# A change to a kernel

A Trainium2 kernel in Tile. Each change is traced through the code before it is run; then its result is given, and at the end why.

## The inputs

From the reference program:

~~~python
D_MODEL = 1024
BATCH = 1
SEQ = 256
DEPTH = 1
RMS_EPS = 1e-6
NEG_INF = -1e30
S5_WIDTH = D_MODEL // 2
S5_GROUP = 16
S5_GROUPS = S5_WIDTH // S5_GROUP
S5_STATE = 64
N_Q_HEADS = 16
N_KV_HEADS = 4
HEAD_DIM = 64
Q_PER_KV = N_Q_HEADS // N_KV_HEADS
WINDOW = 128
ATTN_BLOCK = 128
N_BUCKETS = 32
MAX_DISTANCE = 128
PEER_HEADS = 8
PEER_KEY_DIM = 128
N_SUB_KEYS = 128
N_EXPERTS = N_SUB_KEYS * N_SUB_KEYS
PEER_TOPK = 16
PEER_TOKEN_BLOCK = 128
Q_WIDTH = N_Q_HEADS * HEAD_DIM
KV_WIDTH = N_KV_HEADS * HEAD_DIM
GATE_WIDTH = 2 * D_MODEL
IN_WIDTH = S5_WIDTH + Q_WIDTH + 2 * KV_WIDTH + GATE_WIDTH
DEPTH_2 = 2
NSA_HEADS = 8
NSA_KV_GROUPS = 2
NSA_HEAD_DIM = 64
NSA_BRANCHES = 3
CMP_BLOCK = 32
CMP_STRIDE = 16
CMP_HIDDEN = 256
SEL_BLOCK = 64
N_SELECT = 16
N_LOCAL = 2
WINDOW_2 = 512
NSA_Q_CHUNK = 64
MLA_HEADS = 8
MLA_NOPE_DIM = 64
MLA_ROPE_DIM = 32
MLA_V_DIM = 64
Q_LORA_RANK = 256
KV_LORA_RANK = 128
D_FF = 4 * D_MODEL
ROPE_THETA = 10000.0
NORM_EPS = 1e-6
def setup_inputs(seed=0):
    out = dict(first_inputs(seed))
    for name, value in second_inputs(seed + 1).items():
        if name != "x":
            out[name + "_2"] = value
    return out
def setup_inputs(seed=0):
    import zlib
    import numpy as np
    out = dict(_drawn_inputs(seed))
    spreads = {}
    factors = {'ln1_g': 5.991,
     'b_gate': 8.0,
     's5_lambda_re': 64.0,
     's5_lambda_im': 3.126,
     's5_log_step': 3.26,
     's5_b_re': 4.4,
     's5_b_im': 4.4,
     's5_c_re': 4.396,
     's5_c_im': 4.386,
     'q_norm_g': 8.0,
     'k_norm_g': 8.0,
     'rel_bias_table': 4.192,
     'attn_sinks': 3.594,
     'ln2_g': 8.0,
     'peer_w_query': 3.226,
     'peer_sub_keys': 3.242,
     'peer_u': 3.562,
     'peer_v': 3.293,
     'cmp_pos_k_2': 7.139,
     'mla_q_norm_2': 7.682,
     'mla_kv_norm_2': 3.202,
     'nsa_out_norm_2': 17.093,
     'mla_out_norm_2': 16.419,
     'mlp_norm_2': 2.875}
    for name, (base, spread) in spreads.items():
        noise = np.random.default_rng([zlib.crc32(name.encode()), seed]).standard_normal(out[name].shape)
        drawn = base * np.exp(spread * noise) if base else spread * noise
        out[name] = __import__('jax').numpy.asarray(drawn.astype(out[name].dtype))
    for name, factor in factors.items():
        out[name] = (out[name] * factor).astype(out[name].dtype)
    return out
~~~

## The kernel

This version passes the check below. Parts that the changes do not touch are left out, as marked.

~~~python
import numpy as np
from contextlib import ExitStack
import concourse.bass as bass
import concourse.tile as tile
from concourse import mybir
F32 = mybir.dt.float32
F32R = mybir.dt.float32r
F16 = mybir.dt.float16
U32 = mybir.dt.uint32
AF = mybir.ActivationFunctionType
OP = mybir.AluOpType
AX = mybir.AxisListType
PSUM = bass.MemoryType.PSUM
DRAM = bass.MemoryType.DRAM
T = 256
# ... lines 16 to 22 left out
PU = 'vg vg gv'
PU1 = 'vg'
# ... lines 25 to 27 left out
P2 = 'vg'
P3 = 'v vg'
P5 = 'vg'
N_S = 3
# ... lines 32 to 41 left out
CT = 'ss'
# ... lines 43 to 46 left out
TO = (0,2)
KO = (2,3)
HOLD = 2
NS = 9
TAIL = 2
B1 = 'vg'
B2 = 'v g'
# ... lines 54 to 60 stand in the diff
AT2 = 0
# ... lines 62 to 70 stand in the diff
EARLY = 1
PV = 'gv vg'
PF2 = 'v g'
class Stream:
    def __init__(self, tc, raw, parts, n_raw, n_parts):
        self.nc = tc.nc
        self.raw, self.parts = raw, parts
# ... lines 78 to 81 left out
    def add(self, ap, width, lo):
        self.pieces.append((ap, width, lo))
    def _loads(self, most=None):
        free = self.n_split
        for j in range(self.n_get, self.n_split):
            if self.pieces[j][2] is None:
                free = j
                break
        while self.n_load < min(len(self.pieces), free + (most or self.R)):
            ap, w, _ = self.pieces[self.n_load]
# ... lines 92 to 95 left out
    def _split(self):
# ... lines 97 to 103 left out
        if lo_eng is None:
# ... lines 105 to 109 left out
        for c in range(0, w, n):
            x = slice(c, c + n)
            nc.scalar.copy(hi[:, x], src[:, x])
            eng = nc.vector if lo_eng[c // n % len(lo_eng)] == "v" else nc.gpsimd
            eng.tensor_tensor(out=lo[:, x], in0=src[:, x], in1=hi[:, x].bitcast(F32), op=OP.subtract)
# ... lines 115 to 121 left out
    def get(self, hold=False):
        if not hold:
            self.run_ahead()
        r = self.hl.pop(self.n_get)
        self.n_get += 1
        return r
class Background:
# ... lines 129 to 131 left out
    def add(self, gen):
        self.q.append(gen)
# ... lines 134 to 143 left out
    def step(self, n=1):
        for _ in range(n):
            while self.q and not self._next(self.q[0]):
                pass
# ... lines 148 to 150 left out
class Banks:
    def __init__(self, pool, *banks):
        self.pool, self.banks, self.n = pool, banks, 0
    def tile(self, shape, dt, name, tag=None):
        b = self.banks[self.n % len(self.banks)]
        self.n += 1
        return self.pool.tile(shape, dt, name=name, tag=f"bank{b}", bufs=1)
# ... lines 158 to 164 left out
class Kernel:
    def __init__(self, tc, a, out):
        self.tc, self.nc, self.a, self.out = tc, tc.nc, a, out
    def mm3(self, ps, wh, wl, xh, xl, first, last):
        t = self.nc.tensor
        t.matmul(ps, wh, xh, start=first, stop=False)
        t.matmul(ps, wh, xl, start=False, stop=False)
        t.matmul(ps, wl, xh, start=False, stop=last)
# ... lines 173 to 184 stand in the diff
                step()
    def gemm_n(self, widths, kt, k_per, xh, xl, evict, step=None, hold=0):
        t = self.nc.tensor
        left = len(widths) * (kt // k_per)
        for b, n in enumerate(widths):
# ... lines 190 to 208 stand in the diff
            for i in range(2):
                for h in held:
                    mm(i, *h)
                evict(b, i, ps[i][:, :n])
    def gemm_acc(self, ks, lhs, ps, evict, start=True, tail=TAIL):
        t = self.nc.tensor
        held = []
        def mm(i, k, w, first, last, half=(0, 1)):
            xh, xl = lhs(k)
            ts = slice(128 * i, 128 * i + 128)
            for n in half:
                ns = slice(512 * n, 512 * n + 512)
                t.matmul(ps[i][n], xh[:, ts], w[0][:, ns], start=first, stop=False)
                t.matmul(ps[i][n], xh[:, ts], w[1][:, ns], start=False, stop=False)
                t.matmul(ps[i][n], xl[:, ts], w[0][:, ns], start=False, stop=last)
        for j, k in enumerate(ks):
            w = self.S.get(hold=len(held) > 0)
            if j < len(ks) - tail:
                for i in range(2):
                    mm(i, k, w, j == 0, j == len(ks) - 1)
            else:
                held.append((j, k, w))
        for i in range(2):
            for n in range(2):
                for j, k, w in held:
                    mm(i, k, w, j == 0, j == len(ks) - 1, (n,))
                evict(n, i, ps[i][n])
    def banks(self, *banks):
        return Banks(self.psum, *banks)
    def tokens(self):
        return [self.stay.tile([128, 8, T], F32R, name=n, tag=n) for n in ("xh", "xl")]
    def row_half(self):
        return self.stay.tile([128, 512], F32, name="xr", tag="xr", bufs=XR)
    def acc4(self, *banks):
        b = self.banks(*banks)
# ... lines 244 to 258 stand in the diff
        with self.tc.high_priority():
            if scale is None:
                nc.vector.tensor_tensor(out=hs, in0=ps, in1=hs, op=OP.add)
            else:
                nc.vector.scalar_tensor_tensor(hs, ps, scale, hs, op0=OP.mult, op1=OP.add)
            if sums:
# ... lines 265 to 270 stand in the diff
        for k0 in range(0, n, 4):
            m = min(4, n - k0)
            ps = tp.tile([128, 4, 128], F32, name="tp", tag="tp")
            for k in range(m):
                x = src[:, (k0 + k) * 128:(k0 + k + 1) * 128]
                if rev is None:
                    self.nc.tensor.transpose(ps[:, k], x, self.ident)
# ... lines 278 to 284 stand in the diff
                                     op0=OP.add, op1=OP.add)
        out = v[:, 1:2] if out is None else out
        self.power(out, v[:, 0:1])
        return out
    def norm_h(self, i, gain, xh, xl, tp):
        with self.tc.high_priority():
            self.scaled_t(i, gain, xh, xl, tp, self.rstd(i))
    def gained(self, i, gain, xh, xl, tp):
        with self.tc.high_priority():
            self.scaled_t(i, gain, xh, xl, tp, None)
    def scaled_t(self, i, gain, xh, xl, tp, r):
        for b in range(2):
            xr = self.row_half()
            ns = slice(512 * b, 512 * b + 512)
            x, g = self.h[:, i, ns], gain[:, ns]
            if r is not None:
                self.nc.vector.scalar_tensor_tensor(xr, x, r, g, op0=OP.mult, op1=OP.mult)
            else:
# ... lines 303 to 309 stand in the diff
        nc.vector.tensor_copy(x, self.rstd(i).to_broadcast([128, 128]))
        ps = tp.tile([128, 4, 128], F32, name="tp", tag="tp")
        nc.tensor.transpose(ps[:, 0], x, self.ident)
        nc.scalar.copy(out[:, 128 * i:128 * i + 128], ps[:, 0])
    def rms(self, x, gain, out):
        nc = self.nc
        n = x.shape[-1]
        v = self.small.tile([128, 4], F32, name="nx", tag="nx", bufs=4)
        nc.scalar.activation(out, x, AF.Square, accum_out=v[:, 0:1])
        nc.vector.tensor_scalar(v[:, 1:2], v[:, 0:1], 1.0 / n, 1e-6, op0=OP.mult, op1=OP.add)
        self.power(v[:, 2:3], v[:, 1:2])
        nc.vector.scalar_tensor_tensor(out, x, v[:, 2:3], gain, op0=OP.mult, op1=OP.mult)
    def next_gain(self, name):
        self.gain = self.bcast(self.const, self.a[name], D, "gain")
# ... lines 324 to 327 left out
    def build(self):
        tc, nc, a = self.tc, self.nc, self.a
        with ExitStack() as ctx:
            self.const = ctx.enter_context(tc.tile_pool(name="const", bufs=1))
# ... lines 332 to 334 left out
            self.stay = ctx.enter_context(tc.tile_pool(name="stay", bufs=1))
            self.psum = ctx.enter_context(tc.tile_pool(name="psum", bufs=1, space=PSUM))
            self.dram = ctx.enter_context(tc.tile_pool(name="dram", bufs=1, space=DRAM))
            self.S = Stream(tc, raw, parts, N_RAW, N_PARTS)
            self.plan()
            self.mhalf = self.const.tile([128, 1], F32, name="mhalf")
            nc.vector.memset(self.mhalf, -0.5)
# ... lines 342 to 351 left out
    def load_const(self, name, shape, pool=None, ap=None, tag=None):
        t = (pool or self.const).tile(shape, F32, name=name, tag=tag or name)
        self.nc.sync.dma_start(t, self.a[name] if ap is None else ap)
        return t
    def plan(self):
        S, a = self.S, self.a
        def add(name, lo, width=1024, first=0):
            w = a[name]
# ... lines 360 to 368 stand in the diff
        add("w_out", B3)
        add("peer_w_query", B4, first=FG)
        for i in range(128):
            p = (PU1 if i < NU1 else PU).split()
            S.add(a["peer_u"][i], 1024, p[i % len(p)])
        pv = a["peer_v"].rearrange("(p i) d -> p (i d)", i=128)
        for i in range(128):
            S.add(pv[:, i * 1024:(i + 1) * 1024], 1024, PV.split()[i % len(PV.split())])
        for l in range(2):
# ... lines 378 to 380 left out
            S.add(a[f"w_kv_up_{l}"], 1024, LK)
            add(f"w_in_q_{l}", P2)
            add(f"w_in_k_{l}", P3, 768)
            for n in "kv":
                add(f"cmp_w1_{n}_{l}", None)
# ... lines 386 to 388 left out
    def block1(self):
        tc, nc, a = self.tc, self.nc, self.a
        with ExitStack() as ctx:
            w = ctx.enter_context(tc.tile_pool(name="b1", bufs=1))
            b = self.banks
            self.acc, self.tp, self.sc, self.op = b(0, 1, 2), b(6, 7), b(3, 4), b(5)
# ... lines 395 to 397 left out
    def mixers(self, w):
        tc, nc, a, tp = self.tc, self.nc, self.a, self.tp
        if EARLY == 0:
            self.S.run_ahead()
        if EARLY == 1:
            self.S._loads(1)
        s5p = w.tile([128, 560], F32, name="s5p", tag="S", bufs=N_S)
# ... lines 405 to 409 left out
        oh = w.tile([33, 384], F32, name="oh", tag="P", bufs=2)
        nc.sync.dma_start(oh, a["bucket"])
        self.S.run_ahead()
        s5c = w.tile([128, 1028], F32, name="s5c")
        nc.sync.dma_start(s5c, a["s5p"][:, 560:1588])
        self.vecs = self.load_const("vecs", [128, 16])
# ... lines 416 to 439 stand in the diff
        nc.vector.tensor_scalar(hb, self.vecs, 0.5, None, op0=OP.mult)
        at = Background(tc)
        at.add(self.attn1(w, t))
        cnt = [0]
        def step():
            cnt[0] += 1
# ... lines 446 to 452 stand in the diff
        gl = [w.tile([128, 4, T], F32R, name=f"gl{n}", tag="bu", bufs=2) for n in range(2)]
        sb = w.tile([128, 4, T], F32, name="sb", tag="kd")
        def glu(m, ps):
            if m < 4:
                nc.scalar.activation(sb[:, m], ps, AF.Tanh, scale=0.5)
                return
            m -= 4
            z = w.tile([128, T], F32, name="z", tag="z", bufs=2)
            nc.vector.scalar_tensor_tensor(z, sb[:, m], 1.0, ps, op0=OP.add, op1=OP.mult)
            nc.scalar.activation(gl[0][:, m], z, AF.Copy, scale=0.5)
            nc.vector.scalar_tensor_tensor(gl[1][:, m], z, 0.5, gl[0][:, m].bitcast(F32), op0=OP.mult, op1=OP.subtract)
        self.gemm_t(4, 4, self.y[0], self.y[1], glu, step=lambda: at.step(AT2))
        self.gemm_t(4, 4, gl[0], gl[1], lambda m, ps: nc.vector.scalar_tensor_tensor(
            gates[:, m], gates[:, m], 1.0, ps, op0=OP.add, op1=OP.mult), step=lambda: at.step(AT3))
        at.drain()
        ah, al = self.tokens()
        for i in range(2):
            self.transposed_parts(t.o[:, i], i, ah, al, tp, self.rev)
        mh = w.tile([128, 8, T], F32R, name="mh", tag="bias")
        ml = w.tile([128, 8, T], F32R, name="ml", tag="qtok")
        def mix(m, ps):
# ... lines 474 to 476 left out
            nc.scalar.copy(mh[:, m], z)
            nc.gpsimd.tensor_tensor(out=ml[:, m], in0=z, in1=mh[:, m].bitcast(F32), op=OP.subtract)
        self.gemm_t(8, 8, ah, al, mix)
        return mh, ml
    def reduce_angle(self, w, r, ang, tmp):
# ... lines 482 to 484 left out
        c2 = float(np.float16(2 * np.pi - c1))
        c3 = 2 * np.pi - c1 - c2
        v.tensor_scalar(tmp, ang, float(1 / (2 * np.pi)), magic, op0=OP.mult, op1=OP.add)
        v.tensor_scalar(tmp, tmp, magic, None, op0=OP.subtract)
        for c, src in ((c1, ang), (c2, r), (c3, r)):
            v.scalar_tensor_tensor(r, tmp, -c, src, op0=OP.mult, op1=OP.add)
    def s5_tables(self, w, p, pc, nlist):
# ... lines 492 to 495 left out
        cre, cim = pc[:, 0:512], pc[:, 512:1024]
# ... lines 497 to 506 left out
        v.tensor_tensor(out=t0, in0=r, in1=th_hi.bitcast(F32), op=OP.subtract)
        n = 25
        big = w.tile([128, 5, 16, n], F32, name="bigang", tag="gates")
        ang, rr, kk, lo, sh = [big[:, i] for i in range(5)]
        nb = nlist.unsqueeze(1).to_broadcast([128, 16, n])
        v.tensor_tensor(out=ang, in0=th_hi.bitcast(F32).unsqueeze(2).to_broadcast([128, 16, n]), in1=nb, op=OP.mult)
        v.tensor_tensor(out=lo, in0=t0.unsqueeze(2).to_broadcast([128, 16, n]), in1=nb, op=OP.mult)
        flat = lambda x: x.rearrange("p a b -> p (a b)")
        self.reduce_angle(w, flat(rr), flat(ang), flat(kk))
# ... lines 516 to 524 left out
        yield
# ... lines 526 to 538 left out
        tt(t0, t0, t1, OP.subtract)
        tt(ci, t0, rden, OP.mult)
        bw = w.tile([128, 2, 16, 16], F32, name="bw", tag="P", bufs=2)
        bx = w.tile([128, 2, 16, 2, 16], F32, name="bx", tag="s5x", bufs=2)
        nc.gpsimd.memset(bx, 0.0)
        b3 = lambda x: x.rearrange("p (j c) -> p j c", c=16)
        crb = cr.unsqueeze(2).to_broadcast([128, 16, 16])
        cib = ci.unsqueeze(2).to_broadcast([128, 16, 16])
        for part, (x, z, op) in enumerate(((br, bi, OP.subtract), (bi, br, OP.add))):
            tt(bw[:, 0], b3(x), crb, OP.mult)
            tt(bw[:, 1], b3(z), cib, OP.mult)
            for g in range(2):
                q = slice(64 * g, 64 * g + 64)
                tt(bx[q, part, :, g], bw[q, 0], bw[q, 1], op)
        yield
        bb = self.bb = w.tile([128, 2, 4, 128], F32, name="bb")
        for part in range(2):
            ps = self.tp.tile([128, 4, 128], F32, name="tp", tag="tp")
            for t in range(4):
                nc.tensor.transpose(ps[:, t], bx[:, part, 4 * t:4 * t + 4].rearrange("p j g c -> p (j g c)"), self.ident)
            nc.scalar.copy(bb[:, part], ps)
        cn = self.cn = w.tile([128, 16, 32], F32, name="cn")
        c4 = lambda x: x.rearrange("p (j c) -> p j c", c=32)
        self.cre, self.cim = c4(cre), c4(cim)
        nc.gpsimd.tensor_scalar(cn, c4(cim), -1.0, None, op0=OP.mult)
    def s5_scan(self, w, p, uT):
        nc = self.nc
        v, g, s, te = nc.vector, nc.gpsimd, nc.scalar, nc.tensor
        dsk = p[:, 1024:1028]
        ec, es = self.ec, self.es
        for x in range(8):
            t, j0, n0 = x // 2, 2 * (x % 2), 2 * (x % 4)
            js = slice(2 * x, 2 * x + 2)
            tc, ts = [w.tile([128, 2, 8, 16], F32, name=n, tag=n, bufs=2) for n in ("tabc", "tabs")]
            t1, t2 = [w.tile([128, 2, 8, 16], F32, name=f"tt{n}", tag="z", bufs=2) for n in range(2)]
            e = [g if c == 'g' else v for c in TABE]
            fc, fs = [z[:, js, 0:16].unsqueeze(2).to_broadcast([128, 2, 8, 16]) for z in (ec, es)]
            gc, gs = [z[:, js, 16:24].unsqueeze(3).to_broadcast([128, 2, 8, 16]) for z in (ec, es)]
            e[0].tensor_tensor(out=tc, in0=fc, in1=gc, op=OP.mult)
            e[1].tensor_tensor(out=t1, in0=fs, in1=gs, op=OP.mult)
            e[2].tensor_tensor(out=tc, in0=tc, in1=t1, op=OP.subtract)
# ... lines 580 to 606 stand in the diff
                    v.tensor_tensor_scan(out=dst[:, j, 0], data0=mg(j), data1=src[:, j, 0], initial=0.0,
                                         op0=OP.mult, op1=OP.add)
            yield
            ini = w.tile([128, 6, 2], F32, name="ini", tag="ini", bufs=2)
            er, ei = re[:, :, 0, 127], im[:, :, 0, 127]
            c128, s128 = ec[:, js, 24], es[:, js, 24]
            v.tensor_tensor(out=ini[:, 0], in0=er, in1=c128, op=OP.mult)
            v.tensor_tensor(out=ini[:, 1], in0=ei, in1=s128, op=OP.mult)
            v.tensor_tensor(out=ini[:, 2], in0=er, in1=s128, op=OP.mult)
            v.tensor_tensor(out=ini[:, 3], in0=ei, in1=c128, op=OP.mult)
            v.tensor_tensor(out=ini[:, 4], in0=ini[:, 0], in1=ini[:, 1], op=OP.subtract)
            v.tensor_tensor(out=ini[:, 5], in0=ini[:, 2], in1=ini[:, 3], op=OP.add)
            for j in range(2):
                for src, dst, c in ((q1, re, 4), (q3, im, 5)):
# ... lines 621 to 639 stand in the diff
        y = self.y = [w.tile([128, 4, T], F32R, name=f"y{n}", tag="s5x", bufs=2) for n in range(2)]
        s.activation(uT, uT, AF.Gelu)
        s.copy(y[0], uT)
        v.tensor_tensor(out=y[1], in0=uT, in1=y[0].bitcast(F32), op=OP.subtract)
        yield
    def bias_vec(self, w, tab, oh):
        nc = self.nc
        ps = self.sc.tile([16, 384], F32, name="sc", tag="sc")
        nc.tensor.matmul(ps, tab, oh, start=True, stop=True)
# ... lines 649 to 653 left out
    def attn1_setup(self, w):
        nc, a = self.nc, self.a
        class Att:
            pass
        t = Att()
        bc = lambda name, n: w.tile([128, n], F32, name=name)
        t.gq, t.gk, t.sink = bc("gq", 64), bc("gk", 64), bc("sink", 16)
# ... lines 661 to 666 stand in the diff
        sq = w.tile([128, 2, 8, 64], F32, name="sq", tag="kd")
        t.sq = [sq[:, i] for i in range(2)]
        t.ss = w.tile([128, 2, 20], F32, name="ssq")
        t.r = w.tile([128, 2, 20], F32, name="rq")
        def evict(b, i, ps):
            p = ps.rearrange("p (h c) -> p h c", c=64)
            sq = t.sq[i]
            if b < 2:
                x = t.q[:, i, 8 * b:8 * b + 8]
                n, o = 8, t.ss[:, i, 8 * b:8 * b + 8]
                nc.scalar.copy(x, p)
            else:
                x = t.k[:, i]
# ... lines 680 to 686 stand in the diff
    def attn1(self, w, t):
        nc = self.nc
        v, g, s, te = nc.vector, nc.gpsimd, nc.scalar, nc.tensor
        kd = w.tile([128, 2, 4, 2, 64], F32, name="kd", tag="kd")
# ... lines 691 to 711 stand in the diff
            ps = self.tp.tile([128, 4, 128], F32, name="tp", tag="tp")
            for k in range(4):
                te.transpose(ps[:, k], kd[:, i, k].rearrange("p a b -> p (a b)"), self.ident)
            s.copy(kT[:, :, ts], ps)
            for b in range(2):
                ps = self.tp.tile([128, 4, 128], F32, name="tp", tag="tp")
                for k in range(4):
                    h = 8 * b + 2 * k
                    te.matmul(ps[:, k], t.q[:, i, h:h + 2].rearrange("p a b -> p (a b)"), self.rev, start=True, stop=True)
                (s.copy if b else v.tensor_copy)(qT[:, 4 * b:4 * b + 4, ts], ps)
            yield
# ... lines 723 to 728 left out
        def scores(u):
# ... lines 730 to 732 left out
            S = w.tile([128, 4, 256], F32, name="S", tag="S", bufs=N_S)
            st[u] = S
            for half in range(2):
                rows = slice(64 * half, 64 * half + 64)
                ps = self.sc.tile([128, 2, 256], F32, name="sc", tag="sc")
                for x in range(2):
                    h = 4 * kv + 2 * x + half
                    te.matmul(ps[:, x, :n], qT[rows, h // 2, i * 128:i * 128 + 128], kT[rows, kv, :n],
                              start=True, stop=True)
                for x in range(2):
                    h = 4 * kv + 2 * x + half
                    v.tensor_tensor_reduce(out=S[:, 2 * x + half, :n], in0=ps[:, x, :n], in1=self.bias[:, h, b0:],
                                           scale=1.0, scalar=-3e38, op0=OP.add, op1=OP.max,
                                           accum_out=t.nm[:, i, h:h + 1])
            hs = slice(4 * kv, 4 * kv + 4)
            v.scalar_tensor_tensor(t.nm[:, i, hs], t.nm[:, i, hs], -1.0, t.sink[:, hs], op0=OP.mult, op1=OP.min)
            for x in range(4):
                h = 4 * kv + x
                s.activation(S[:, x, :n], S[:, x, :n], AF.Exp, bias=t.nm[:, i, h:h + 1], scale=1.0,
                             accum_out=t.sum[:, i, h:h + 1])
        def transposes(u):
            i, kv = units[u]
            P = w.tile([128, 2, 4, 128], F32, name="P", tag="P", bufs=2)
            for c in range(i + 1):
                ps = self.tp.tile([128, 4, 128], F32, name="tp", tag="tp")
                for x in range(4):
                    te.transpose(ps[:, x], st[u][:, x, c * 128:c * 128 + 128], self.ident)
                (s.copy if PC[c] == 's' else v.tensor_copy)(P[:, c], ps)
            st[u] = P
        def values(u):
# ... lines 763 to 765 left out
            for x in range(4):
                for c in range(i + 1):
                    te.matmul(t.ops[:, 4 * (kv % 2) + x], st[u][:, c, x], t.v[:, c, kv], start=c == 0, stop=c == i)
            if kv % 2:
                b = kv // 2
                hs = slice(8 * b, 8 * b + 8)
# ... lines 772 to 776 left out
                v.tensor_tensor(out=t.o[:, i, 512 * b:512 * b + 512].rearrange("p (h c) -> p h c", c=64),
                                in0=t.ops, in1=d.unsqueeze(2).to_broadcast([128, 8, 64]), op=OP.mult)
        for u in range(len(units) + 3):
# ... lines 780 to 785 left out
            yield
    def peer(self):
        tc, nc, a = self.tc, self.nc, self.a
        v, g, s, te = nc.vector, nc.gpsimd, nc.scalar, nc.tensor
        self.bg = Background(tc, LATE)
        with ExitStack() as outer:
# ... lines 792 to 796 left out
            def scratch(shape, dt=F32):
                n = int(np.prod(shape[1:]))
# ... lines 799 to 802 left out
                if len(shape) == 2:
                    return x
                names = "abcd"[:len(shape) - 1]
                kw = {c: d for c, d in zip(names, shape[1:])}
                return x.rearrange(f"p ({' '.join(names)}) -> p {' '.join(names)}", **kw)
            with ExitStack() as ctx:
                w = ctx.enter_context(tc.tile_pool(name="pu", bufs=1))
                self.acc, tp, gp = self.banks(0, 1, 2), self.banks(7, 6), self.banks(3, 4)
                xh, xl = self.tokens()
                for i in range(2):
                    self.norm_h(i, self.gain, xh, xl, tp)
# ... lines 814 to 818 left out
                v.tensor_copy(io4, iota.unsqueeze(2).to_broadcast([128, 128, 4]))
                qT = scratch([128, 8, T])
                self.gemm_t(8, 8, xh, xl, lambda m, ps: s.copy(qT[:, m], ps))
                ids = [w.tile([128, T], F16, name=n) for n in ("i1", "i2", "gh", "gl")]
                self.bg.add(self.topk(w, tp, scratch, qT, sk, iota, ids))
                done = {"t": 0, "c": 0, "q": 0, "oh": {}}
                spare = self.const.tile([128, 4, 128, 4], F16, name="spare", tag="gain")
                def onehots(q):
                    ts = slice(4 * q, 4 * q + 4)
                    b = lambda x: x[:, ts].unsqueeze(1).to_broadcast([128, 128, 4])
                    oh = self.stay.tile([128, 2, 128, 4], F16, name="oh", tag="xr", bufs=XR)
# ... lines 830 to 835 left out
                def quad(q):
# ... lines 837 to 843 left out
                    for t in range(4):
                        te.matmul(ps[:, t], A[:, :, t], Bh[:, :, t], start=True, stop=False)
                        te.matmul(ps[:, t], A[:, :, t], Bl[:, :, t], start=False, stop=True)
# ... lines 847 to 854 left out
                def evict(m, ps):
                    t = done["t"]
                    if t:
                        tmp = w.tile([128, T], F32, name="gt", tag="gt", bufs=2)
                        s.activation(tmp[:, :t], ps[:, :t], AF.Gelu)
                        v.tensor_tensor(out=store[:, m, :t], in0=tmp[:, :t], in1=store[:, m, :t], op=OP.mult)
# ... lines 861 to 863 left out
                def step():
                    c = done["c"]
                    self.bg.step(STEP(c))
                    if c >= FIRST - 6:
                        self.bg.drain()
                    want = (T // 4 * (c - FIRST)) // (127 - FIRST)
                    while done["q"] < min(want, T // 4):
                        quad(done["q"])
                self.gemm_t(128, 8, xh, xl, evict, step=step)
                while done["q"] < T // 4:
                    quad(done["q"])
            with ExitStack() as ctx:
# ... lines 876 to 879 left out
                def split(c):
                    wh = w.tile([128, T], F32R, name="wh", tag="wh", bufs=3)
                    wl = w.tile([128, T], F32R, name="wl", tag="wl", bufs=3)
                    s.copy(wh, store[:, c])
                    v.tensor_tensor(out=wl, in0=store[:, c], in1=wh.bitcast(F32), op=OP.subtract)
                    parts[c] = wh, wl
# ... lines 886 to 893 left out
    def topk(self, w, tp, scratch, qT, sk, iota, ids):
        nc = self.nc
        v, g, s, te = nc.vector, nc.gpsimd, nc.scalar, nc.tensor
        sc = scratch([128, 2, 8, 128])
        vals, idx = scratch([128, 8, 2, 16]), scratch([128, 8, 2, 16], U32)
        rest = scratch([128, 2, 128])
        cand, crest = scratch([128, 2, 256]), scratch([128, 2, 256])
        best, pos = scratch([128, 8, 16]), scratch([128, 8, 16], U32)
        pu = scratch([128, 2, 128], U32)
# ... lines 903 to 907 left out
        v.tensor_copy(io16, iota[:, 0:16].unsqueeze(2).to_broadcast([128, 16, 8]))
# ... lines 909 to 917 left out
        for i in range(2):
            ts = slice(128 * i, 128 * i + 128)
            for hg in range(2):
                for k in range(2):
                    ps = tp.tile([128, 4, 128], F32, name="tp", tag="tp")
                    rows = slice(64 * k, 64 * k + 64)
                    for x in range(4):
                        h = 4 * hg + x
                        te.matmul(ps[:, x], qT[rows, h, ts], sk[rows, h], start=True, stop=True)
                    s.copy(sc[:, k, 4 * hg:4 * hg + 4], ps)
                yield
            for h in range(8):
                for k in range(2):
                    top16(sc[:, k, h], rest[:, k], vals[:, h, k], idx[:, h, k])
                    yield
                c = cand[:, h % 2]
                g.tensor_tensor(out=c.rearrange("p (a b) -> p a b", b=16),
                                in0=vals[:, h, 0].unsqueeze(2).to_broadcast([128, 16, 16]),
                                in1=vals[:, h, 1].unsqueeze(1).to_broadcast([128, 16, 16]), op=OP.add)
                top16(c, crest[:, h % 2], best[:, h], pos[:, h])
                yield
            v.tensor_copy(idf.rearrange("p k j h -> p h k j"), idx)
            p = pos.rearrange("p h k -> p (h k)")
            v.tensor_scalar(pu[:, 0], p, 4, None, op0=OP.logical_shift_right)
# ... lines 942 to 944 left out
            yield
            for k in range(2):
                v.tensor_tensor(out=eq, in0=pf[:, k].unsqueeze(1).to_broadcast([128, 16, 16, 8]),
                                in1=io16.unsqueeze(2).to_broadcast([128, 16, 16, 8]), op=OP.is_equal)
                v.tensor_tensor(out=eq, in0=eq, in1=idf[:, k].unsqueeze(2).to_broadcast([128, 16, 16, 8]), op=OP.mult)
                yield
# ... lines 951 to 953 left out
                yield
            e = e3[:, 2].rearrange("p (h s) -> p h s", s=16)
            v.tensor_tensor(out=e, in0=best, in1=best[:, :, 0:1].to_broadcast([128, 8, 16]), op=OP.subtract)
# ... lines 957 to 959 left out
            v.tensor_tensor(out=e, in0=e, in1=sm[:, 1].unsqueeze(2).to_broadcast([128, 8, 16]), op=OP.mult)
            yield
            ps = tp.tile([128, 4, 128], F32, name="tp", tag="tp")
            for k in range(3):
                te.transpose(ps[:, k], e3[:, k], self.ident)
            v.tensor_copy(ids[0][:, ts], ps[:, 0])
            v.tensor_copy(ids[1][:, ts], ps[:, 1])
            v.tensor_scalar(ids[2][:, ts], ps[:, 2], 1024.0, None, op0=OP.mult)
            v.scalar_tensor_tensor(ids[3][:, ts], ps[:, 2], 1024.0, ids[2][:, ts], op0=OP.mult, op1=OP.subtract)
            yield
# ... lines 970 to 972 left out
    def rope(self, w, x, dim, tab, outs):
        nc = self.nc
        h, n = dim // 2, x.shape[1]
# ... lines 976 to 979 left out
        b = lambda k: tab[:, k].unsqueeze(1).unsqueeze(1).to_broadcast([128, n, 2, h])
        nc.vector.tensor_tensor(out=xc, in0=x4, in1=b(0), op=OP.mult)
        nc.vector.tensor_tensor(out=xs, in0=x4, in1=b(1), op=OP.mult)
        for e, o in zip((nc.vector, nc.gpsimd), outs):
            e.tensor_tensor(out=o[:, :, 0:h], in0=xc[:, :, 0], in1=xs[:, :, 1], op=OP.subtract)
# ... lines 985 to 990 left out
    def attention2(self, l):
        tc, nc, a = self.tc, self.nc, self.a
        v, g, s, te = nc.vector, nc.gpsimd, nc.scalar, nc.tensor
        with ExitStack() as ctx:
            w = ctx.enter_context(tc.tile_pool(name=f"l{l}", bufs=1))
            self.acc, tp, sc, op = [self.banks(*b) for b in (((0, 1, 2), (4, 5), (6, 7), (3,)),
                                                             ((6, 7, 3), (5, 4), (0, 1), (2,)))[l]]
            xh, xl = self.tokens()
# ... lines 999 to 1001 left out
            for i in range(2):
                self.gained(i, self.gain, xh, xl, tp)
# ... lines 1004 to 1012 left out
            kd = w.tile([128, 2, 6, 2, 64], F32, name="kd")
# ... lines 1014 to 1020 left out
            def latents(b, i, ps):
# ... lines 1022 to 1024 left out
                self.rope(w, ps[:, 408:440].unsqueeze(1), 32, rope_b[:, i], [pe])
                g.tensor_copy(mk[:, i, :, 64:96], pe.to_broadcast([128, 8, 32]))
                self.rms(ccq[:, i, 0:256], g_lat[:, 0:256], cxr[i][:, 0:256])
                self.rms(ccq[:, i, 256:384], g_lat[:, 256:384], cxr[i][:, 256:384])
            def vals(b, i, ps):
# ... lines 1030 to 1032 left out
                s.activation(vd[:, i], p[:, 4:6].unsqueeze(2).to_broadcast([128, 2, 2, 64]), AF.Copy, scale=r)
            def keys(b, i, ps):
                self.rope(w, ps.rearrange("p (n d) -> p n d", d=64), 64, rope_a[:, i],
                          [kd[:, i, :, 0], kd[:, i, :, 1]])
            def queries(b, i, ps):
                self.rope(w, ps.rearrange("p (n d) -> p n d", d=64), 64, rope_a[:, i], [qt[:, i]])
            def q_up(b, i, ps):
                p = ps.rearrange("p (n d) -> p n d", d=96)
                hs = slice(4 * b, 4 * b + 4)
                s.copy(mq[:, i, hs, 0:64], p[:, :, 0:64])
                self.rope(w, p[:, :, 64:96], 32, self.rope_b[:, i], [mq[:, i, hs, 64:96]])
            def kv_up(b, i, ps):
                p = ps.rearrange("p (n d) -> p n d", d=128)
                hs = slice(4 * b, 4 * b + 4)
                s.copy(mk[:, i, hs, 0:64], p[:, :, 0:64])
                s.copy(mv[:, i, hs], p[:, :, 64:128])
            ch = w.tile([128, 3, T], F32R, name="ch")
            cl = w.tile([128, 3, T], F32R, name="cl")
            self.gemm_n([440], 8, 2, xh, xl, latents)
            self.gemm_n([384], 8, 2, xh, xl, vals)
# ... lines 1053 to 1055 left out
            w2 = {n: misc[:, 328 + 256 * j:584 + 256 * j].rearrange("p (h d c) -> p h d c", h=2, d=2)
                  for j, n in enumerate("kv")}
            pos = {n: misc[:, 840 + 16 * j:856 + 16 * j] for j, n in enumerate("kv")}
# ... lines 1059 to 1061 left out
            for i in range(2):
                self.transposed_parts(cxr[i], i, ch, cl, tp)
            self.gemm_n([384, 384], 2, 2, ch[:, 0:2], cl[:, 0:2], q_up)
            wh, wl = self.S.get()
            for i in range(2):
                x1, x2 = [c[:, 2, 128 * i:128 * i + 128] for c in (ch, cl)]
                for b in range(2):
                    ps = self.acc.tile([128, 512], F32, name="acc", tag="acc")
                    n = slice(512 * b, 512 * b + 512)
                    te.matmul(ps, x1, wh[:, n], start=True, stop=False)
                    te.matmul(ps, x1, wl[:, n], start=False, stop=False)
                    te.matmul(ps, x2, wh[:, n], start=False, stop=True)
# ... lines 1074 to 1079 left out
            halves = (slice(0, 64), slice(64, 128))
# ... lines 1081 to 1083 left out
            def mla_t(i, b, n):
                src, dst = ((mq, mT[:, 0]), (mk, mT[:, 1]))[n]
                ps = tp.tile([128, 4, 128], F32, name="tp", tag="tp")
                for k in range(4):
                    te.transpose(ps[0:96, k], src[:, i, 4 * b + k], self.ident)
                (s.copy if MT[n] == 's' else v.tensor_copy)(dst[0:96, 4 * b:4 * b + 4, 128 * i:128 * i + 128], ps[0:96])
            def cmp_t(i):
                ts = slice(128 * i, 128 * i + 128)
                ps = tp.tile([128, 4, 128], F32, name="tp", tag="tp")
# ... lines 1093 to 1101 left out
                ps = tp.tile([128, 4, 128], F32, name="tp", tag="tp")
# ... lines 1103 to 1107 left out
                ps = tp.tile([128, 4, 128], F32, name="tp", tag="tp")
# ... lines 1109 to 1113 left out
            sums = w.tile([128, 24, 2], F32, name="sums")
# ... lines 1115 to 1138 left out
                ps = tp.tile([128, 2, 32], F32, name="tp", tag="tp")
# ... lines 1140 to 1162 left out
            def cmp_branch(i):
                ts = slice(128 * i, 128 * i + 128)
                S = w.tile([128, 8, 16], F32, name="Sc", tag="Sc", bufs=2)
# ... lines 1166 to 1180 left out
                ps = tp.tile([128, 128], F32, name="tp", tag="tp")
# ... lines 1182 to 1192 left out
            def scores(u):
                br, i, b = u
                n = 128 * (i + 1)
                S = w.tile([128, 4, 256], F32, name="S", tag="S", bufs=3)
                st[u] = S
                ts = slice(128 * i, 128 * i + 128)
                for x in range(2):
                    ps = sc.tile([128, 2, 256], F32, name="sc", tag="sc")
# ... lines 1201 to 1218 left out
                    ps = tp.tile([128, 4, 128], F32, name="tp", tag="tp")
# ... lines 1220 to 1317 left out
    def mlp(self, l):
        tc, nc = self.tc, self.nc
        v, s = nc.vector, nc.scalar
        with ExitStack() as ctx:
# ... lines 1322 to 1324 left out
            with ExitStack() as c1:
                self.acc, tp = (self.banks(6, 7, 3), self.banks(4, 5)) if l == 0 else (self.banks(0, 1, 2), self.banks(5, 4))
                xh, xl = self.tokens()
                row = w.tile([128, T], F32, name="row")
# ... lines 1329 to 1335 left out
                def evict(m, ps):
# ... lines 1337 to 1479 left out
~~~

## The check

Each version is built for the chip and then run in the instruction-level simulator with its race detector on. The run must end, and the outputs must be finite and agree with the reference within bounds. A version can fail by a data race, a semaphore race, a deadlock, NaN or inf, wrong values, a read of memory that it has not written, or a refusal by the build. The simulator fills memory that was never written with NaN and refuses most reads of bytes that still belong to an earlier tile. Tile gives a tile its slot at its first write; tiles of one tag take their slots in the order in which the code first writes them, while other ready work may be reordered; a deadlock over slots is found when the kernel is built. The race detector takes semaphore waits and drains, with what follows from them, as order. Queue order serves between TensorE's matmuls and transposes, except in the row-tile case below; on another engine it does not order a compute instruction's write after an earlier compute instruction's read, whatever the distance. It also counts as data races, when nothing orders them, two engines on one PSUM bank and 32-partition quadrant, reads included; two matmuls from different row tiles of one tiling mode into one bank and quadrant; and two Pool instructions in which different Q7 cores both read or both write the same 16 partitions, the cores being counted from each operand's start partition. A wait on an engine's compute instruction covers its earlier compute instructions. Most reads of SBUF or PSUM bytes last written under another tensor's name are refused, padding included.

## Change 1, to the kernel above

~~~diff
--- before.py
+++ after.py
@@ -54,7 +54,6 @@
 B3 = 'v g'
 B4 = 'v g'
 TABE = 'vvvvg'
-ROTE = 'gvgvvgv'
 PC = 'vs'
 AT0 = 2
 AT1 = 1
@@ -62,9 +61,6 @@
 AT3 = 0
 Q1 = 2
 Q2 = 2
-A1 = 'v vg'
-A2 = 'v'
-A3 = 'g v'
 A4 = 'g'
 CUT = 2
 XR = 4
@@ -173,12 +169,13 @@
     def gemm_t(self, n_sub, kt, xh, xl, evict, m_per=None, pool=None, step=None):
         m_per = m_per or 8 // kt
         for s in range(n_sub):
-            wh, wl = self.S.get()
-            wh = wh.rearrange("p (k m c) -> p k m c", k=kt, c=128)
-            wl = wl.rearrange("p (k m c) -> p k m c", k=kt, c=128)
+            wh, wl = [x and x.rearrange("p (k m c) -> p k m c", k=kt, c=128) for x in self.S.get()]
             for m in range(m_per):
                 ps = self.acc.tile([128, T], F32, name="acc", tag="acc")
                 for k in range(kt):
+                    if wl is None:
+                        self.nc.tensor.matmul(ps, wh[:, k, m], xh[:, k], start=k == 0, stop=k == kt - 1)
+                        continue
                     self.mm3(ps, wh[:, k, m], wl[:, k, m], xh[:, k], xl[:, k], k == 0, k == kt - 1)
                 evict(s * m_per + m, ps)
             if step:
@@ -190,19 +187,24 @@
             ps = [self.acc.tile([128, 512], F32, name="acc", tag="acc") for _ in range(2)]
             held = []
             def mm(i, k, wh, wl):
-                x1, x2 = xh[:, k, i * 128:(i + 1) * 128], xl[:, k, i * 128:(i + 1) * 128]
-                o = ps[i][:, :n]
+                ts = slice(i * 128, (i + 1) * 128)
+                o, x1 = ps[i][:, :n], xh[:, k, ts]
+                if wl is None:
+                    t.matmul(o, x1, wh, start=k == 0, stop=k == kt - 1)
+                    return
+                x2 = xl[:, k, ts]
                 t.matmul(o, x1, wh, start=k == 0, stop=False)
                 t.matmul(o, x1, wl, start=False, stop=False)
                 t.matmul(o, x2, wh, start=False, stop=k == kt - 1)
             for k0 in range(0, kt, k_per):
-                wh, wl = [x.rearrange("p (k c) -> p k c", c=n) for x in self.S.get(hold=len(held) > 0)]
+                w = [x and x.rearrange("p (k c) -> p k c", c=n) for x in self.S.get(hold=len(held) > 0)]
                 for kk in range(k_per):
+                    wk = [x and x[:, kk] for x in w]
                     if left <= hold:
-                        held.append((k0 + kk, wh[:, kk], wl[:, kk]))
+                        held.append((k0 + kk, *wk))
                         continue
                     for i in range(2):
-                        mm(i, k0 + kk, wh[:, kk], wl[:, kk])
+                        mm(i, k0 + kk, *wk)
                 left -= 1
                 if step:
                     step()
@@ -244,15 +246,6 @@
         return [[b.tile([128, 512], F32, name="acc4") for n in range(2)] for i in range(2)]
     def power(self, out, v):
         self.nc.gpsimd.tensor_tensor(out=out, in0=v, in1=self.mhalf, op=OP.pow)
-    def rsqrt(self, w, y, x):
-        v = self.nc.vector
-        tmp = w.tile(list(x.shape), F32, name="newton")
-        v.tensor_scalar(y.bitcast(U32), x.bitcast(U32), 1, None, op0=OP.logical_shift_right)
-        v.tensor_scalar(y.bitcast(U32), y.bitcast(U32), -1.0, float(0x5f3759df), op0=OP.mult, op1=OP.add)
-        for _ in range(4):
-            v.tensor_tensor(out=tmp, in0=y, in1=y, op=OP.mult)
-            v.scalar_tensor_tensor(tmp, tmp, -0.5, x, op0=OP.mult, op1=OP.mult)
-            v.scalar_tensor_tensor(y, tmp, 1.5, y, op0=OP.add, op1=OP.mult)
     def residual(self, b, i, ps, sums=True, scale=None):
         nc = self.nc
         hs = self.h[:, i, b * 512:(b + 1) * 512]
@@ -265,6 +258,8 @@
                 nc.scalar.activation(ps, hs, AF.Square, scale=1.0 / 32, accum_out=self.hss[:, i, b:b + 1])
     def split_t(self, ps, xh, xl):
         self.nc.scalar.copy(xh, ps)
+        if xl is None:
+            return
         self.nc.vector.tensor_tensor(out=xl, in0=ps, in1=xh.bitcast(F32), op=OP.subtract)
     def transposed_parts(self, src, i, xh, xl, tp, rev=None):
         n = src.shape[-1] // 128
@@ -278,7 +273,7 @@
                 else:
                     self.nc.tensor.matmul(ps[:, k], x, rev, start=True, stop=True)
             ts = slice(128 * i, 128 * i + 128)
-            self.split_t(ps[:, :m], xh[:, k0:k0 + m, ts], xl[:, k0:k0 + m, ts])
+            self.split_t(ps[:, :m], xh[:, k0:k0 + m, ts], xl and xl[:, k0:k0 + m, ts])
     def rstd(self, i, out=None):
         v = self.small.tile([128, 2], F32, name="nv", tag="nv", bufs=4)
         self.nc.vector.tensor_scalar(v[:, 0:1], self.hss[:, i, 0:1], self.hss[:, i, 1:2], 1e-6,
@@ -303,7 +298,7 @@
                 e = self.nc.gpsimd if XG[2 * i + b] == 'g' else self.nc.vector
                 e.tensor_tensor(out=xr, in0=x, in1=g, op=OP.mult)
             ks = slice(4 * b, 4 * b + 4)
-            self.transposed_parts(xr, i, xh[:, ks], xl[:, ks], tp)
+            self.transposed_parts(xr, i, xh[:, ks], xl and xl[:, ks], tp)
     def rstd_row(self, out, i, tp, work):
         nc = self.nc
         x = work.tile([128, 128], F32, name="rb", tag="rb")
@@ -360,9 +355,9 @@
             lo = lo.split() if lo else [None]
             for i in range(w.shape[0]):
                 S.add(w[i], width, "g" if i < first else lo[i % len(lo)])
-        add("w_in_u", A1)
-        add("w_in_qkv", A2)
-        add("w_in_g", A3)
+        add("w_in_u", None)
+        add("w_in_qkv", None)
+        add("w_in_g", None)
         add("s5_w_glu", A4)
         add("w_s5_branch", B1)
         add("w_attn_branch", B2)
@@ -416,24 +411,24 @@
         self.rev = self.load_const("rev", [128, 128], w)
         self.rope_a = self.load_const("rope_a", [128, 2, 2, 32])
         self.rope_b = self.load_const("rope_b", [128, 2, 2, 16])
-        xh, xl = self.tokens()
+        xt = self.stay.tile([128, 8, T], F32, name="xt", tag="xh")
         junk = self.sc.tile([128, 512], F32, name="sc", tag="sc")
         for i in range(2):
             for b in range(2):
                 nc.scalar.activation(junk, self.h[:, i, 512 * b:512 * b + 512], AF.Square, scale=1.0 / 32,
                                      accum_out=self.hss[:, i, b:b + 1])
-            self.norm_h(i, self.gain, xh, xl, tp)
+            self.norm_h(i, self.gain, xt, None, tp)
         self.next_gain("ln2_g")
         bvec = self.bias_vec(w, tab, oh)
         uT = w.tile([128, 4, T], F32, name="uT")
         s5 = Background(tc)
         s5.add(self.s5_tables(w, s5p, s5c, nlist))
-        self.gemm_t(4, 8, xh, xl, lambda m, ps: nc.scalar.copy(uT[:, m], ps), step=s5.step)
+        self.gemm_t(4, 8, xt, None, lambda m, ps: nc.scalar.copy(uT[:, m], ps), step=s5.step)
         s5.drain()
         self.bias = w.tile([128, 16, 256], F32, name="bias", tag="bias")
         s5.add(self.s5_scan(w, s5c, uT))
         t = self.attn1_setup(w)
-        self.gemm_n([512] * 3, 8, 2, xh, xl, t.evict, step=lambda: s5.step(Q1))
+        self.gemm_n([512] * 3, 8, 2, xt, None, t.evict, step=lambda: s5.step(Q1))
         nc.sync.dma_start(self.bias, bass.AP(tensor=bvec.tensor, offset=bvec.offset, ap=[[1, 128], [384, 16], [1, 256]]))
         gates = w.tile([128, 16, T], F32, name="gates", tag="gates")
         hb = w.tile([128, 16], F32, name="hb")
@@ -446,7 +441,7 @@
             s5.step(Q2)
             if cnt[0] >= AT0 and cnt[0] % AT1 == 0:
                 at.step()
-        self.gemm_t(16, 8, xh, xl,
+        self.gemm_t(16, 8, xt, None,
                     lambda m, ps: nc.scalar.activation(gates[:, m], ps, AF.Tanh, bias=hb[:, m:m + 1], scale=0.5),
                     step=step)
         s5.drain()
@@ -580,27 +575,27 @@
             e[3].tensor_tensor(out=ts, in0=fc, in1=gs, op=OP.mult)
             e[4].tensor_tensor(out=t2, in0=fs, in1=gc, op=OP.mult)
             v.scalar_tensor_tensor(ts, ts, -1.0, t2, op0=OP.mult, op1=OP.subtract)
+            ps = [self.sc.tile([128, 2, T], F32, name="sc", tag="sc") for _ in range(2)]
+            for part in range(2):
+                for j in range(2):
+                    rows = slice(32 * (j0 + j), 32 * (j0 + j) + 32)
+                    te.matmul(ps[j][:, part], self.bb[rows, part, t], uT[rows, t], start=True, stop=True)
+            yield
+            tabs = [x.rearrange("p j a b -> p j (a b)") for x in (tc, ts)]
+            cb, sb = [x.unsqueeze(2).to_broadcast([128, 2, 2, 128]) for x in tabs]
+            q = w.tile([128, 2, 2, 2, 2, 128], F32, name="s5x", tag="s5x", bufs=2)
+            (q1, q3), (q2, q4) = [[q[:, i, :, part] for part in range(2)] for i in range(2)]
+            for j in range(2):
+                bu = ps[j].rearrange("p c (u t) -> p (c u) t", u=2)
+                for i in range(2):
+                    v.tensor_tensor(out=q[:, i, j].rearrange("p c u t -> p (c u) t"), in0=bu,
+                                    in1=tabs[i][:, j].unsqueeze(1).to_broadcast([128, 4, 128]), op=OP.mult)
+            v.tensor_tensor(out=q1, in0=q1, in1=q4, op=OP.subtract)
+            yield
+            v.tensor_tensor(out=q3, in0=q3, in1=q2, op=OP.add)
             bu = w.tile([128, 2, 2, T], F32, name="bu", tag="bu", bufs=2)
-            for j in range(2):
-                ps = self.sc.tile([128, 2, T], F32, name="sc", tag="sc")
-                for part in range(2):
-                    rows = slice(32 * (j0 + j), 32 * (j0 + j) + 32)
-                    te.matmul(ps[:, part], self.bb[rows, part, t], uT[rows, t], start=True, stop=True)
-                s.copy(bu[:, j], ps)
-            yield
-            cb, sb = [x.rearrange("p j a b -> p j (a b)").unsqueeze(2).to_broadcast([128, 2, 2, 128]) for x in (tc, ts)]
-            q = w.tile([128, 3, 2, 2, 128], F32, name="s5x", tag="s5x", bufs=2)
-            q1, q2, q3 = [q[:, i] for i in range(3)]
             b4v = bu.rearrange("p j c (u t) -> p c j u t", u=2)
             re, im = b4v[:, 0], b4v[:, 1]
-            f = [g if c == 'g' else v for c in ROTE]
-            v.tensor_tensor(out=q1, in0=re, in1=cb, op=OP.mult)
-            f[0].tensor_tensor(out=q2, in0=im, in1=sb, op=OP.mult)
-            f[1].tensor_tensor(out=q3, in0=im, in1=cb, op=OP.mult)
-            v.tensor_tensor(out=q1, in0=q1, in1=q2, op=OP.subtract)
-            f[2].tensor_tensor(out=q2, in0=re, in1=sb, op=OP.mult)
-            yield
-            v.tensor_tensor(out=q3, in0=q3, in1=q2, op=OP.add)
             mg = lambda j: self.mag[:, 2 * x + j:2 * x + j + 1].to_broadcast([128, 128])
             for j in range(2):
                 for src, dst in ((q1, re), (q3, im)):
@@ -621,19 +616,18 @@
                     v.tensor_tensor_scan(out=dst[:, j, 1], data0=mg(j), data1=src[:, j, 1],
                                          initial=ini[:, c, j:j + 1], op0=OP.mult, op1=OP.add)
             yield
-            f[3].tensor_tensor(out=q2, in0=im, in1=sb, op=OP.mult)
-            f[4].tensor_tensor(out=q1, in0=re, in1=cb, op=OP.mult)
-            f[5].tensor_tensor(out=q3, in0=re, in1=sb, op=OP.mult)
-            f[6].tensor_tensor(out=im, in0=im, in1=cb, op=OP.mult)
+            v.tensor_tensor(out=q2, in0=im, in1=sb, op=OP.mult)
+            v.tensor_tensor(out=q1, in0=re, in1=cb, op=OP.mult)
+            v.tensor_tensor(out=q3, in0=re, in1=sb, op=OP.mult)
+            v.tensor_tensor(out=im, in0=im, in1=cb, op=OP.mult)
             yield
             if j0 == 0:
                 yps = self.tp.tile([128, T], F32, name="tp", tag="tp")
-            for j in range(2):
-                jj = 2 * x + j
-                r = 32 * (j0 + j)
-                terms = ((self.cre[:, jj], q1), (self.cre[:, jj], q2), (self.cim[:, jj], q3), (self.cn[:, jj], im))
-                for i, (c, z) in enumerate(terms):
-                    te.matmul(yps[r:r + 32].rearrange("p (u t) -> p u t", u=2), c, z[:, j], start=i == 0, stop=i == 3)
+            for i, (c, z) in enumerate(((self.cre, q2), (self.cre, q1), (self.cim, q3), (self.cn, im))):
+                for j in range(2):
+                    r = 32 * (j0 + j)
+                    te.matmul(yps[r:r + 32].rearrange("p (u t) -> p u t", u=2), c[:, 2 * x + j], z[:, j],
+                              start=i == 0, stop=i == 3)
             if j0:
                 v.scalar_tensor_tensor(uT[:, t], uT[:, t], dsk[:, t:t + 1], yps, op0=OP.mult, op1=OP.add)
             yield
@@ -661,6 +655,7 @@
         for dst, name, n in ((t.gq, "q_norm_g", 64), (t.gk, "k_norm_g", 64), (t.sink, "attn_sinks", 16)):
             nc.sync.dma_start(dst, bass.AP(tensor=a[name].tensor, offset=a[name].offset, ap=[[0, 128], [1, n]]))
         nc.vector.tensor_scalar(t.sink, t.sink, -1.0, None, op0=OP.mult)
+        nc.vector.tensor_tensor(out=t.gk, in0=t.gk, in1=t.gq, op=OP.mult)
         t.q = w.tile([128, 2, 16, 64], F32, name="qtok", tag="qtok")
         t.k = w.tile([128, 2, 4, 64], F32, name="ktok")
         t.v = w.tile([128, 2, 4, 64], F32, name="vtok")
@@ -680,7 +675,7 @@
                 n, o = 4, t.ss[:, i, 16:20]
                 nc.scalar.copy(x, p[:, 0:4])
                 nc.scalar.copy(t.v[:, i], p[:, 4:8])
-            nc.gpsimd.tensor_tensor(out=sq[:, :n], in0=x, in1=x, op=OP.mult)
+            nc.scalar.activation(sq[:, :n], p[:, :n], AF.Square)
             nc.vector.tensor_reduce(out=o, in_=sq[:, :n], axis=AX.X, op=OP.add)
         t.evict = evict
         return t
@@ -691,21 +686,19 @@
         qT = w.tile([128, 8, T], F32, name="qT", tag="qT")
         kT = w.tile([128, 4, T], F32, name="kT")
         v.tensor_scalar(t.ss, t.ss, 1.0 / 64, 1e-6, op0=OP.mult, op1=OP.add)
-        self.rsqrt(w, t.r, t.ss)
+        g.tensor_tensor(out=t.r, in0=t.ss, in1=self.mhalf.unsqueeze(1).to_broadcast([128, 2, 20]), op=OP.pow)
         v.tensor_scalar(t.r[:, :, 0:16], t.r[:, :, 0:16], 0.125, None, op0=OP.mult)
         yield
         for i in range(2):
             kr = t.r[:, i, 16:20].unsqueeze(2).to_broadcast([128, 4, 64])
             gk = t.gk.unsqueeze(1).to_broadcast([128, 4, 64])
             v.tensor_tensor(out=t.k[:, i], in0=t.k[:, i], in1=kr, op=OP.mult)
-            for d in range(2):
-                v.tensor_tensor(out=kd[:, i, :, d], in0=t.k[:, i], in1=gk, op=OP.mult)
+            v.tensor_tensor(out=kd[:, i, :, 0], in0=t.k[:, i], in1=gk, op=OP.mult)
+            s.copy(kd[:, i, :, 1], kd[:, i, :, 0])
             for b in range(2):
                 q = t.q[:, i, 8 * b:8 * b + 8]
                 rq = t.r[:, i, 8 * b:8 * b + 8].unsqueeze(2).to_broadcast([128, 8, 64])
-                gq = t.gq.unsqueeze(1).to_broadcast([128, 8, 64])
                 v.tensor_tensor(out=q, in0=q, in1=rq, op=OP.mult)
-                g.tensor_tensor(out=q, in0=q, in1=gq, op=OP.mult)
             yield
         for i in range(2):
             ts = slice(i * 128, i * 128 + 128)
~~~

### Trace

1. The hunks in order.
- Constants `ROTE`, `A1`, `A2`, `A3` removed.
- `gemm_t`, `gemm_n`: a single-matmul path when `wl is None`; PSUM tiles `acc` as before.
- `rsqrt` removed, with its tile `newton`.
- `split_t`, `transposed_parts`, `scaled_t`: `xl` may be `None`.
- `plan`: `w_in_u`, `w_in_qkv`, `w_in_g` added with `lo=None`.
- `mixers`: F32 tile `xt` under tag `xh` replaces `xh`, `xl`.
- `s5_scan`, first part: two `sc` PSUM tiles, matmul loops swapped, VectorE reads PSUM, `q` grows from 3 to 4 blocks under tag `s5x`, and `bu` is allocated later.
- `s5_scan`, second part: the rotations move to VectorE, and the `yps` matmuls are interleaved over `j`.
- `attn1_setup`: `t.gk *= t.gq`; the square moves to ScalarE and reads PSUM.
- `attn1`: `pow` on GpSimd, `kd` duplicated by `s.copy`, the `gq` multiply dropped.

2. The `None` path. `add("cmp_w1_...", None)` already feeds unsplit pieces, and `_split` has `if lo_eng is None:`. Its body is left out, so the dtype and slot of the returned tile are not visible.
`x and x.rearrange(...)` yields `None` for a `None` lo part. It needs an AP to be truthy, which the printed lines do not show.
For `kt=8`, `m_per = 1`: k=0 has `start=True` and k=7 has `stop=True`, so there is one group per `acc` tile. `xt` is F32, and the kernel already runs F32 matmuls such as `te.matmul(ps[:, part], self.bb[...], uT[...])`.
`xt[:, ks, ts]` is written by `nc.scalar.copy(xh, ps)` for i=0,1 and b=0,1, which covers all 8×256 columns before the first gemm.

3. Raw slots. In `_loads`, `free` stops at the first piece in `n_get..n_split` with `lo is None`, so loads do not pass an unsplit piece that is still waiting. In `gemm_n([512]*3, 8, 2, ...)`, `hold=0` and `left` runs 12 down to 1, so nothing is held. Each piece is consumed by matmuls directly after `get`. No slot cycle shows here.

4. Tag `xh` has one buffer. `xt` is last read by the gate gemm. The next tile of that tag is `ah` from `self.tokens()`, written after `at.drain()`. The readers of `xt` do not depend on `ah`. The size is 8×256×4 = 8192 B in both cases.

5. The B·u matmuls. `self.sc = b(3, 4)` alternates, so `ps[0]` and `ps[1]` take different banks, each 2×256×4 = 2048 B.
- x=0: j0=0, rows 0:32 go to `ps[0]` and rows 32:64 to `ps[1]`.
- x=1: j0=2, rows 64:96 and 96:128.
- x=7: the same rows as x=1, with t=3.

Do two row tiles hit one bank? Within one x, each bank gets one row tile for both parts. Between trips, the new tile in that bank needs the release of the old one, which follows its VectorE readers. That wait orders the two row tiles.
The second `start=True` (part 1) clears the bank's bits. The Trainium skill, "PSUM — Partial Sum Buffer", says that this clears bits and not data, so part 0 keeps its values.

6. Can holding both `sc` banks across the `yield` deadlock? `attn1` shares `self.sc` in `scores` and is stepped between `s5` steps. Suppose `scores` is traced in the gap.
- Its tile is the next in tag `bank3` and waits for the release of `ps[0]`.
- That release needs the `q` multiplies on VectorE, which are traced later, and those need an `s5x` slot.
- The tag has 2 buffers. The slot comes from the `q` of trip x−2 (or `bx` for the early trips), whose readers were all traced earlier.
- The `yps` tile for this trip comes later still and does not gate these multiplies.

Tile may reorder other ready work, so the multiplies can be placed ahead of the stalled score matmuls and their reducers. No cycle follows from the printed lines. The step counts in `step` are not worked through here.

7. The `q` layout is `[p, i, j, c, u, t]`. `q[:, i, j]` as `(c u) t` is [128,4,128], matching `bu = ps[j]` as `(c u) t`, and each multiply has one PSUM input.
- q1 = re·c, q3 = im·c, q2 = re·s, q4 = im·s.
- New: `q1 - q4` = re·c − im·s and `q3 + q2` = im·c + re·s.
- Old: q1 = re·c − im·s and q3 = im·c + re·s. These are identical.

All four blocks are written before they are read. `q` is 16×128×4 = 8192 B against 6144 B before. The largest other tile in the tag is `y` at 4096 B and `bx` at 2×16×2×16×4 = 4096 B. The pool `b1` grows by 2×2048 B and loses 160 B of `newton`. The total cannot be formed from the printed lines.

8. `bu` is first written by the scans. `dst[:, j, 0]` covers u=0 for re and im and both j, before `er, ei = re[:, :, 0, 127], ...` are read. `dst[:, j, 1]` covers u=1 before `q2 = im*sb` reads whole blocks. No byte of `bu` is read unwritten. The later `gl` tiles of tag `bu` are written after `s5.drain()`.

9. The interleaved `yps` groups. For x=0 the order is (i0, r=0, start), (i0, r=32, start), (i1, r=0), and so on. Does the second start wipe the first group's bits? The Trainium skill, "PSUM — Partial Sum Buffer", gives the zero region as the bank times the quadrants written, and calls groups in different quadrants of one bank independent. With M=32, the outputs 0:32 and 32:64 are separate quadrants, as are 64:96 and 96:128 for odd x.
`c` spans all 128 partitions, so these are column tiles of one row tile. The pairs (cre,q2), (cre,q1), (cim,q3), (cn,im) are the same four terms. `z[:, j]` is still [128,2,128].

10. The square from PSUM. `nc.scalar.activation(sq[:, :n], p[:, :n], AF.Square)` runs on ScalarE, the engine that also does `nc.scalar.copy(x, p)`, so one engine reads the bank. For b=2, `p[:, :4]` equals the source of `t.k`. The reuse of `sq` across b is a write after the `tensor_reduce` read, which Tile tracks.

11. `pow` on GpSimd. All operands are in SBUF and start at partition 0. `mhalf` [128,1] becomes [128,1,1] and broadcasts to [128,2,20]. The base is `ss/64 + 1e-6` > 0, so the result is finite. `t.ss` is fully written: 0:8, 8:16 and 16:20 for both i.

12. The gain fold. The score is Σ_d (q·rq·gq)(k·rk·gk). Both gains are per-dimension vectors shared by all heads, so moving `gq` into `gk` gives the same product. `self.rev` multiplies on the token side and leaves d alone. `s.copy(kd[:, i, :, 1], kd[:, i, :, 0])` reads what VectorE wrote on the previous line, and the two slices are disjoint. Removing the GpSimd multiply leaves the `te.matmul` on `t.q` depending on the VectorE write directly.

13. Weighing. No certain fault was found. Full F32 matmuls are no less exact than the three-term split. What stays possible is a space refusal from the 4 KiB growth of `s5x`, a slot cycle over banks 3 and 4, and the unseen `None` branch of `_split`. The riskiest new access is the interleaved accumulation into `yps[r:r + 32]`. It is closed by `r = 32 * (j0 + j)`, which gives each group its own quadrant. The forecast is a pass.

Verdict before the run: it passes the check (chance of passing: 66 in 100).

### Result

The version passed the check. It also gave the right result on a Trainium2 chip.

## Why change 1 passed

A near version failed with a data race:

~~~text
PsumBankConflict: PSUM bank conflict (core 0): PE WRITE(sc_319) and the earlier PE WRITE(sc_319) both use PSUM bank 3, partitions 0-31, and nothing orders them: the earlier instruction is PE instruction #63 and engine PE is only synchronized with PE instructions through #56. PSUM collision: two Tensor Engine matmuls from different row tiles (stationary operands at SBUF partitions 32 and 0, tiling mode 32x128) write the same PSUM bank quadrant (partitions 0-127 and 0-127) without ordering. The PE array runs different row tiles of one tiling mode concurrently; on trn2 this is NRT error 1004 (PSUM_COLLISION) at 4 or more fp32 columns per matmul and silently wrong sums at 1-2 columns.
[cut]
~~~

From that version to this one:

~~~diff
--- before.py
+++ after.py
@@ -580,16 +580,16 @@
                 for j in range(2):
                     rows = slice(32 * (j0 + j), 32 * (j0 + j) + 32)
-                    p = (part + j) % 2
-                    te.matmul(ps[p][:, j], self.bb[rows, p, t], uT[rows, t], start=True, stop=True)
+                    te.matmul(ps[j][:, part], self.bb[rows, part, t], uT[rows, t], start=True, stop=True)
             yield
-            cb, sb = [x.rearrange("p j a b -> p j (a b)").unsqueeze(2).to_broadcast([128, 2, 2, 128]) for x in (tc, ts)]
-            q = w.tile([128, 3, 2, 2, 128], F32, name="s5x", tag="s5x", bufs=2)
-            q1, q2, q3 = [q[:, i] for i in range(3)]
-            re, im = [x.rearrange("p j (u t) -> p j u t", u=2) for x in ps]
-            v.tensor_tensor(out=q1, in0=re, in1=cb, op=OP.mult)
-            v.tensor_tensor(out=q2, in0=im, in1=sb, op=OP.mult)
-            v.tensor_tensor(out=q3, in0=im, in1=cb, op=OP.mult)
-            v.tensor_tensor(out=q1, in0=q1, in1=q2, op=OP.subtract)
-            v.tensor_tensor(out=q2, in0=re, in1=sb, op=OP.mult)
+            tabs = [x.rearrange("p j a b -> p j (a b)") for x in (tc, ts)]
+            cb, sb = [x.unsqueeze(2).to_broadcast([128, 2, 2, 128]) for x in tabs]
+            q = w.tile([128, 2, 2, 2, 2, 128], F32, name="s5x", tag="s5x", bufs=2)
+            (q1, q3), (q2, q4) = [[q[:, i, :, part] for part in range(2)] for i in range(2)]
+            for j in range(2):
+                bu = ps[j].rearrange("p c (u t) -> p (c u) t", u=2)
+                for i in range(2):
+                    v.tensor_tensor(out=q[:, i, j].rearrange("p c u t -> p (c u) t"), in0=bu,
+                                    in1=tabs[i][:, j].unsqueeze(1).to_broadcast([128, 4, 128]), op=OP.mult)
+            v.tensor_tensor(out=q1, in0=q1, in1=q4, op=OP.subtract)
             yield
             v.tensor_tensor(out=q3, in0=q3, in1=q2, op=OP.add)
~~~

The tightest place is the B·u matmuls in `s5_scan`. Each contracts over 32 partitions, `rows = slice(32 * (j0 + j), 32 * (j0 + j) + 32)`, so `j` picks the row tile, and each output spans all 128 PSUM partitions. The rule is in the Trainium skill, "PSUM — Partial Sum Buffer": different row tiles may not write one bank and quadrant at once. The message says the same.

The line that keeps it is `te.matmul(ps[j][:, part], ...)`. The bank follows `j`, so each tile of 2×256×4 = 2048 B receives one row tile. The kernel before the change was protected likewise, with one `ps` per `j`.

The near version wrote `ps[p][:, j]` with `p = (part + j) % 2`. For `j0 = 0` the four matmuls go to `ps[0]` (rows from 0), `ps[1]` (32), `ps[1]` (0) and `ps[0]` (32). Each bank gets both row tiles with queue order only. The message names `sc_319` in bank 3 with stationary operands at partitions 32 and 0, likely the fourth matmul against the first. The near version on a chip: not run.

The new `q` layout follows from this choice, since `ps[j]` holds both parts for one `j`.

The trace in hindsight. The forecast was right. Step 5 decided it: "each bank gets one row tile for both parts".

Step 6 is false in one clause: "The `yps` tile for this trip comes later still". `if j0 == 0:` allocates it on even `x` only, so an odd trip uses the tile of trip x−1.

Step 13 ranked the `yps` accumulation as riskiest, while the near run broke at the matmuls of step 5.

Step 3 misreads one line: "loads do not pass an unsplit piece that is still waiting". The printed bound is `free + (most or self.R)`, so without `most` loads may run up to `self.R` − 1 pieces past that piece.

Steps 2 and 3 rested on left-out lines of `_split` and `_loads`, step 6 on step counts not worked through. The result settles these, the truthiness of an AP, the slot cycle over banks 3 and 4, and the 4096 B growth of `s5x`.

To carry over. When a change reorders or re-indexes matmuls whose stationary operands start at different 32-partition row tiles, list the PSUM bank and partitions of each one. Check that two row tiles of one tiling mode never write one bank and quadrant with only queue order between them.
